# A change to a kernel

A Trainium2 kernel in raw Bass. Each change is traced through the code before it is run; then its result is given, and at the end why.

## The inputs

From the reference program:

~~~python
D_MODEL = 1024
BATCH = 1
SEQ = 1024
DEPTH = 1
DA_HEADS = 4
DA_HEAD_DIM = 64
DA_V_DIM = 2 * DA_HEAD_DIM
DA_QK_WIDTH = DA_HEADS * 2 * DA_HEAD_DIM
DA_WIDTH = DA_HEADS * DA_V_DIM
Q_BLOCK = 128
HB_HEADS = 4
HB_HEAD_DIM = 64
HB_WIDTH = HB_HEADS * HB_HEAD_DIM
MAX_NEG_LOGIT = 80.0
GC_HEADS = 4
GC_KEY_DIM = 32
GC_VAL_DIM = 64
GC_KEY_WIDTH = GC_HEADS * GC_KEY_DIM
GC_WIDTH = GC_HEADS * GC_VAL_DIM
GC_GATE_RANK = 16
GC_GATE_NORMALIZER = 16.0
CHUNK = 64
N_BRANCH = 3
D_FF = 4 * D_MODEL
N_MOD = 6
EPS = 1e-6
IN_SIZES = (DA_QK_WIDTH, DA_QK_WIDTH, DA_WIDTH,
            HB_WIDTH, HB_WIDTH, HB_WIDTH, HB_WIDTH, HB_WIDTH,
            GC_KEY_WIDTH, GC_KEY_WIDTH, GC_WIDTH, GC_WIDTH,
            GC_GATE_RANK, GC_GATE_RANK,
            N_BRANCH * D_MODEL)
D_IN = (2 * DA_QK_WIDTH + DA_WIDTH + 5 * HB_WIDTH + 2 * GC_KEY_WIDTH + 2 * GC_WIDTH
        + 2 * GC_GATE_RANK + N_BRANCH * D_MODEL)
DEPTH_2 = 2
HEAD_DIM = 64
ROPE_THETA = 500000.0
GRID_W = 64
def setup_inputs(seed=0):
    out = dict(first_inputs(seed))
    for name, value in second_inputs(seed + 1).items():
        if name != "x":
            out[name + "_2"] = value
    return out
def setup_inputs(seed=0):
    import zlib
    import numpy as np
    out = dict(_drawn_inputs(seed))
    spreads = {}
    factors = {'diff_subln_g': 4.325,
     'hgrn_norm_g': 4.165,
     'gla_gate_b': 4.848,
     'gla_norm_g': 4.706,
     'norm_mix_2': 2.85,
     'even_gmlp_norm_2': 4.384,
     'even_b_spatial_2': 4.292,
     'odd_cq_norm_2': 8.0,
     'odd_ckv_norm_2': 8.0,
     'odd_dq_norm_2': 8.0,
     'odd_dk_norm_2': 8.0,
     'final_norm_2': 2.837}
    for name, (base, spread) in spreads.items():
        noise = np.random.default_rng([zlib.crc32(name.encode()), seed]).standard_normal(out[name].shape)
        drawn = base * np.exp(spread * noise) if base else spread * noise
        out[name] = __import__('jax').numpy.asarray(drawn.astype(out[name].dtype))
    for name, factor in factors.items():
        out[name] = (out[name] * factor).astype(out[name].dtype)
    return out
~~~

## The kernel

This version passes the check below. Parts that the changes do not touch are left out, as marked.

~~~python
import concourse.bass as bass
from concourse import mybir
from concourse.alu_op_type import AluOpType as ALU
from contextlib import ExitStack
import numpy as np
F32 = mybir.dt.float32
F32R = mybir.dt.float32r
U32 = mybir.dt.uint32
U8 = mybir.dt.uint8
ACT = mybir.ActivationFunctionType
AX = mybir.AxisListType
P = 128
S = 1024
D = 1024
NT = S // P
KD = D // P
HALF = 512
# ... lines 18 to 30 left out
    def sb(self, name, shape, dt=F32):
        return self.ctx.enter_context(self.nc.sbuf_tensor(f"{self.name}_{name}", shape, dt))
# ... lines 33 to 47 left out
        self.start, self.per, self.base = self.n, per, i * per
# ... lines 49 to 67 left out
    def wait(self, eng, g, i=0, per=0):
# ... lines 69 to 152 left out
def norm_stage(nc, m, name, src, gain, scale=None, shift=None, keep=None, turned=True, ahead=None):
    with Stage(nc, name) as st:
# ... lines 155 to 161 left out
        par_in, squared, mean_in, root, dve_done, h_ready, h_free, turned_up, tp_free, stored, kept, stepped = (
# ... lines 163 to 256 left out
class Attention:
    def __init__(self, st, units, maps, scale, bias=None):
        self.units, self.maps, self.scale, self.bias = units, maps, scale, bias
        self.n_sc = 2 * maps
        self.S = st.ps("scores", [P, 4, HALF])
        self.TP = st.ps("turned", [P, NT, P])
# ... lines 263 to 269 left out
        (self.scored, self.s_free, self.shifted, self.exped, self.mixed, self.turned_p, self.tp_free,
         self.sc_free, self.evacuated, self.pv_done, self.out_done) = (
            st.sem(x) for x in ("scored", "s_free", "shifted", "exped", "mixed", "turned_p", "tp_free",
# ... lines 273 to 285 left out
    def pe(self, pe, i, queries, keys, values, ident):
        U, M = self.units, self.maps
        for u in range(-1, U + 1):
            if u + 1 < U:
                for mp in range(M):
                    n = (u + 1) * M + mp
                    pe.wait_ge(self.s_free, i * (U * M) + (n + 1))
# ... lines 293 to 295 left out
                    pe.matmul(self.S[:, b + 1, :], q, k[:, HALF:S], start=True, stop=True).then_inc(self.scored, 1)
            if 0 <= u < U:
                pe.wait_ge(self.mixed if M == 2 else self.exped, i * U + (u + 1))
                pe.wait_ge(self.tp_free, i * U + (u + 1))
# ... lines 300 to 303 left out
            if u >= 1:
                w = u - 1
                v = values(w)
                pe.wait_ge(self.evacuated, i * U + (w + 1))
                pe.wait_ge(self.out_done, i * U + (w + 1))
# ... lines 309 to 312 left out
    def act(self, act, i):
        U, M = self.units, self.maps
        for u in range(-1, U):
            if u + 1 < U:
                for mp in range(M):
                    n = (u + 1) * M + mp
                    act.wait_ge(self.shifted, i * (U * M) + (n + 1))
                    sc = self.sc[:, n % self.n_sc, :]
                    nm, rs = self.nm[:, n % self.n_sc:n % self.n_sc + 1], n % (4 * M)
                    if self.bias is not None:
                        act.activation(sc, sc, ACT.Exp, bias=nm, scale=-1.0,
                                       accum_out=self.rs[:, rs:rs + 1]).then_inc(self.exped, 1)
                    else:
                        act.activation(sc, self.score_view(n), ACT.Exp, bias=nm, scale=self.scale,
                                       accum_out=self.rs[:, rs:rs + 1]).then_inc(self.exped, 1)
                        act.wait_ge(self.exped, i * (U * M) + (n + 1))
                        act.nop().then_inc(self.s_free, 1)
            if u >= 0:
                act.wait_ge(self.turned_p, i * U + (u + 1))
                act.nop().then_inc(self.sc_free, 1)
                act.wait_ge(self.out_done, i * U + (u + 1))
                act.activation(self.pT[:, u % 2, :, :], self.TP[:, :, :], ACT.Copy).then_inc(self.evacuated, 1)
                act.wait_ge(self.evacuated, i * U + (u + 1))
                act.nop().then_inc(self.tp_free, 1)
    def dve_steps(self):
        U, M = self.units, self.maps
        return U * M * (0 if self.bias is not None else 1) + U * (2 if M == 2 else 0) + U
    def dve(self, dve, i, step, out, bias=None, minus_lam=None):
        U, M = self.units, self.maps
        for u in range(-1, U + 1):
            if u + 1 < U:
                dve.wait_ge(self.sc_free, i * U + (u + 2))
                for mp in range(M):
                    n = (u + 1) * M + mp
                    dve.wait_ge(self.scored, i * (U * M) + (n + 1))
                    nm = self.nm[:, n % self.n_sc:n % self.n_sc + 1]
                    if self.bias is not None:
                        dve.memset(self.wait_taker[:], 0.0)
                        dve.tensor_tensor_reduce(out=self.sc[:, n % self.n_sc, :], in0=self.score_view(n),
                                                 in1=bias(u + 1), scale=-self.scale, scalar=-LOWEST,
                                                 op0=ALU.add, op1=ALU.min, accum_out=nm).then_inc(self.shifted, 1)
                        dve.wait_ge(self.shifted, i * (U * M) + (n + 1))
                        dve.nop().then_inc(self.s_free, 1)
                    else:
                        step(dve.tensor_reduce(nm, self.score_view(n), AX.X, ALU.max, negate=True))
                        dve.tensor_scalar(nm, nm, self.scale, None, ALU.mult).then_inc(self.shifted, 1)
            if M == 2 and 0 <= u < U:
                n = u * M
                dve.wait_ge(self.exped, i * (U * M) + (n + 2))
# ... lines 362 to 366 left out
            if u >= 1:
                w = u - 1
                dve.wait_ge(self.pv_done, i * U + (w + 1))
# ... lines 370 to 379 left out
def turn_over(pe, psum, src, ident, done, free, tiles=range(KD)):
# ... lines 381 to 386 left out
def take_turned(act, psum, dst, done, free, tiles=range(KD)):
    ks = slice(tiles[0], tiles[-1] + 1)
    for t in range(NT):
        act.wait_ge(done, t + 1)
        act.activation(dst[:, ks, t * P:(t + 1) * P], psum[:, t % 2, ks, :], ACT.Copy).then_inc(free, 1)
def gemm_stage(nc, m, kind):
    with Stage(nc, f"{kind}_gemm") as st:
# ... lines 394 to 403 left out
        A, TP = st.ps("acc", [P, 4, HALF]), st.ps("tp", [P, 2, HALF])
        (par_in, h_split, w_split, done, x_in, x_ready, xt_done, y_in, root_in, root, stepped) = (
            st.sem(s_) for s_ in ("par_in", "h_split", "w_split", "done", "x_in", "x_ready", "xt_done", "y_in",
                                  "root_in", "root", "stepped"))
# ... lines 408 to 484 left out
        def _(act):
            for n in range(N + 1):
                if n < N:
# ... lines 488 to 491 left out
                    act.activation(x[:, n % 3, 0:WIDE], A[:, n % 4, 0:WIDE], ACT.Copy).then_inc(x_in, 1)
# ... lines 493 to 495 left out
                if n >= 1:
# ... lines 497 to 500 left out
                    act.activation(y[:, i % 2, :, :], TP[:, i % 2, 0:NB * P].rearrange("p (j n) -> p j n", n=P),
                                   ACT.Copy).then_inc(y_in, 1)
        @block.vector
        def _(dve):
# ... lines 505 to 510 left out
            for q in range(4):
                toks = slice(q * 2 * P, (q + 1) * 2 * P)
                split(step, dve, m["hT"][:, :, toks], h_high[:, :, toks], h_low[:, :, toks]).then_inc(h_split, 1)
# ... lines 514 to 544 left out
def odd_gemm_stage(nc, m):
    with Stage(nc, "odd_gemm") as st:
# ... lines 547 to 561 left out
        A, TP, CT = st.ps("acc", [P, 4, HALF]), st.ps("tp", [P, 2, HALF]), st.ps("ct", [P, 2, HALF])
# ... lines 563 to 658 left out
        def _(act):
            def cast_h(q):
                toks = slice(q * 2 * P, (q + 1) * 2 * P)
                act.activation(h_high[:, :, toks], m["hT"][:, :, toks], ACT.Copy).then_inc(h_cast, 1)
            def cast_w(s_):
# ... lines 664 to 669 left out
                act.activation(w_of(w_high, s_, s_ % 2), w_of(buf, s_, slots[s_]), ACT.Copy).then_inc(w_cast, 1)
# ... lines 671 to 675 left out
            for t in range(NT):
                act.wait_ge(low_done, t + 1)
                act.activation(low[:, t, :], A[:, t % 4, 0:LOW], ACT.Copy).then_inc(low_in, 1)
            m["ring"].release(act)
            cast_w(2)
            for n in range(N + 1):
                if n < N:
# ... lines 683 to 686 left out
                    act.activation(x[:, n % 3, :], A[:, (NT + n) % 4, 0:WIDE], ACT.Copy).then_inc(x_in, 1)
# ... lines 688 to 692 left out
                if 4 <= n < 7:
                    act.wait_ge(ct_done, n - 3)
                    act.activation(c_high[:, n - 4, :], CT[:, :, :].rearrange("p a n -> p (a n)"), ACT.Copy).then_inc(ct_in, 1)
                if n >= 1:
# ... lines 697 to 700 left out
                    act.activation(y[:, i % 2, :, :], TP[:, i % 2, 0:NB * P].rearrange("p (j n) -> p j n", n=P),
                                   ACT.Copy).then_inc(y_in, 1)
        @block.vector
        def _(dve):
# ... lines 705 to 708 left out
                dve.tensor_tensor(h_low[:, :, toks], m["hT"][:, :, toks], h_high[:, :, toks].bitcast(F32), ALU.subtract)\
                   .then_inc(h_split, 1)
            def low_w(s_):
                dve.wait_ge(w_cast, s_ + 1)
                dve.tensor_tensor(w_of(buf_r, s_, slots[s_]), w_of(buf, s_, slots[s_]),
                                  w_of(w_high, s_, s_ % 2).bitcast(F32), ALU.subtract).then_inc(w_split, 1)
# ... lines 715 to 736 left out
            dve.tensor_tensor(ckv, ckv, gckv[:, :].unsqueeze(1).to_broadcast([P, NT, KR]), ALU.mult).then_inc(low_ready, 1)
# ... lines 738 to 742 left out
            for n in range(N):
# ... lines 744 to 750 left out
                if 4 < n <= 7:
                    dve.wait_ge(ct_in, n - 4)
                    dve.tensor_tensor(c_low[:, n - 5, :], CT[:, :, :].rearrange("p a n -> p (a n)"),
                                      c_high[:, n - 5, :].bitcast(F32), ALU.subtract).then_inc(ct_used, 1)
# ... lines 755 to 767 left out
def mla_gemm_stage(nc, m):
    with Stage(nc, "mla_gemm") as st:
        G, W, WH, RO = 4, 96, 320, 32
# ... lines 771 to 779 left out
        A, TP = st.ps("acc", [P, 4, HALF]), st.ps("tp", [P, 2, 2 * G, P])
        w_in, par_in, w_cast, w_split, done, x_in, x_ready, xt_done, y_in, stepped = (
# ... lines 782 to 835 left out
        def _(act):
            act.wait_ge(w_in, 16)
            act.activation(w_high[:, :, :], w[:, :, :], ACT.Copy).then_inc(w_cast, 1)
            for n in range(N + 1):
# ... lines 840 to 851 left out
                if n >= 1:
# ... lines 853 to 856 left out
                    act.activation(y[:, i % 2, :, :], TP[0:W, i % 2, :, :], ACT.Copy).then_inc(y_in, 1)
        @block.vector
        def _(dve):
            step = Steps(dve, stepped)
            dve.wait_ge(w_cast, 1)
            dve.tensor_tensor(w_low[:, :, :], w[:, :, :], w_high[:, :, :].bitcast(F32), ALU.subtract).then_inc(w_split, 1)
# ... lines 863 to 872 left out
def heads_stage(nc, m, kind):
    with Stage(nc, kind) as st:
# ... lines 875 to 893 left out
        TP = st.ps("turned", [P, 2, 4, P])
        OR = st.ps("outs", [P, 2, HALF])
        (table_in, high, low, scored, shifted, exped, t_done, ev_act, ev_dve, inverse, wide, r_done, r_in, pv_done,
         normed) = (
            st.sem(x) for x in ("table_in", "high", "low", "scored", "shifted", "exped", "t_done", "ev_act", "ev_dve",
# ... lines 899 to 930 left out
        def _(pe):
            for n in range(-1, N + 1):
                if n + 1 < N:
# ... lines 934 to 937 left out
                    if n >= 0:
                        pe.wait_ge(shifted, 2 * (n + 1))
# ... lines 940 to 961 left out
                def turn(hd):
                    u = 2 * n + hd
                    pe.wait_ge(exped, u + 1)
# ... lines 965 to 995 left out
        def _(act):
            def take(u):
# ... lines 998 to 1000 left out
                act.activation(pT[:, u % 3, 0:4, :], TP[:, 0, :, :], ACT.Copy).then_inc(ev_act, 1)
            def exp(u):
                act.wait_ge(shifted, u + 1)
                act.activation(sc[:, u % 3, :], sc[:, u % 3, :], ACT.Exp, bias=nm[:, u % 4:u % 4 + 1], scale=-1.0,
                               accum_out=rs[:, u % 8:u % 8 + 1]).then_inc(exped, 1)
            for n in range(-1, N + 1):
                if n == -1 or (n % NT == 5 and n // NT + 1 < PAIRS):
# ... lines 1008 to 1011 left out
                    act.activation(qk_high[(slice(None), p % 2) + rest], qk[(slice(None), p % 2) + rest], ACT.Copy).then_inc(high, 1)
# ... lines 1013 to 1018 left out
                if 0 <= n < N:
# ... lines 1020 to 1023 left out
                    act.activation(rib[:, n % 2, :].rearrange("p (h c) -> p h c", h=2),
                                   ri[:, c:c + 2].unsqueeze(2).to_broadcast([P, 2, 64]), ACT.Copy).then_inc(wide, 1)
                if n + 1 < N:
                    exp(2 * n + 3)
                if n >= 1 and n % 2 == 0:
# ... lines 1029 to 1032 left out
                    act.activation(rsb[:], OR[:, g % 2, 2 * P:4 * P], ACT.Copy).then_inc(r_in, 1)
        @block.vector
        def _(dve):
# ... lines 1036 to 1040 left out
            def shift(u):
# ... lines 1042 to 1046 left out
                dve.tensor_tensor_reduce(out=sc[:, u % 3, :],
                                         in0=SA[:, 2 * (u % 2):2 * (u % 2) + 2, :].rearrange("p a n -> p (a n)"),
                                         in1=table[:, c:c + S], scale=-scale, scalar=-LOWEST, op0=ALU.add, op1=ALU.min,
                                         accum_out=nm[:, u % 4:u % 4 + 1]).then_inc(shifted, 1)
            def take(u):
# ... lines 1052 to 1054 left out
                dve.tensor_copy(pT[:, u % 3, 4:8, :], TP[:, 1, :, :]).then_inc(ev_dve, 1)
            for n in range(-1, N + 1):
                if n == -1 or (n % NT == 6 and n // NT + 1 < PAIRS):
# ... lines 1058 to 1060 left out
                    dve.tensor_tensor(qk_low[of], qk[of], qk_high[of].bitcast(F32), ALU.subtract).then_inc(low, 1)
# ... lines 1062 to 1067 left out
                if 0 <= n < N:
                    dve.wait_ge(exped, 2 * n + 2)
# ... lines 1070 to 1078 left out
                    dve.tensor_tensor(m["hT"][:, K0 + p, o:o + 2 * P], OR[:, g % 2, 0:2 * P], rsb[:], ALU.mult)\
                       .then_inc(normed, 1)
def merge_stage(nc, m):
    with Stage(nc, "merge") as st:
# ... lines 1083 to 1088 left out
        U = st.ps("up", [P, 4, HALF])
        turned, taken, u_done, u_free, sig_done, stepped = (
            st.sem(x) for x in ("turned", "taken", "u_done", "u_free", "sig_done", "stepped"))
# ... lines 1092 to 1133 left out
        def _(dve):
            step = Steps(dve, stepped)
            for n in range(3 * N):
# ... lines 1137 to 1142 left out
                dve.tensor_tensor(to, sig[:, n % 3, :], U[:, n % 4, :], ALU.mult).then_inc(u_free, 1)
# ... lines 1144 to 1146 left out
def diff_gemm_stage(nc, m):
    with Stage(nc, "diff_gemm") as st:
# ... lines 1149 to 1154 left out
        A = st.ps("acc", [P, 4, HALF])
# ... lines 1156 to 1213 left out
        def _(act):
            def cast_h(q):
                toks = slice(q * 2 * P, (q + 1) * 2 * P)
                act.activation(h_high[:, :, toks], m["hT"][:, :, toks], ACT.Copy).then_inc(h_cast, 1)
            def cast_w(s_):
# ... lines 1219 to 1221 left out
                act.activation(flat(w_high, s_, s_ % 2), flat(buf, s_, s_ % RING), ACT.Copy).then_inc(w_cast, 1)
# ... lines 1223 to 1226 left out
            for n in range(N):
# ... lines 1228 to 1230 left out
                act.activation(x[:, n % KEEP, :], A[:, n % 4, :], ACT.Copy).then_inc(x_in, 1)
# ... lines 1232 to 1236 left out
        def _(dve):
# ... lines 1238 to 1240 left out
                dve.tensor_tensor(h_low[:, :, toks], m["hT"][:, :, toks], h_high[:, :, toks].bitcast(F32), ALU.subtract)\
                   .then_inc(h_split, 1)
            def low_w(s_):
                dve.wait_ge(w_cast, s_ + 1)
                dve.tensor_tensor(flat(buf_r, s_, s_ % RING), flat(buf, s_, s_ % RING),
                                  flat(w_high, s_, s_ % 2).bitcast(F32), ALU.subtract).then_inc(w_split, 1)
# ... lines 1247 to 1252 left out
def diff_stage(nc, m):
    with Stage(nc, "diff") as st:
# ... lines 1255 to 1267 left out
        TP = st.ps("turned", [P, 2, 4, P])
        O = st.ps("outs", [P, 2, HALF])
        (par_in, v_in, high, low, scored, shifted, exped, mixed, t_done, ev, pv_done, normed, root_in, root, stepped) = (
            st.sem(x) for x in ("par_in", "v_in", "high", "low", "scored", "shifted", "exped", "mixed", "t_done", "ev",
# ... lines 1272 to 1276 left out
        def _(sp):
            def load(h):
# ... lines 1279 to 1282 left out
                if h >= 2:
                    sp.wait_ge(shifted, 2 * NT * (h - 1))
# ... lines 1285 to 1295 left out
        def _(pe):
            for n in range(-1, N + 2):
                if n + 1 < N:
# ... lines 1299 to 1302 left out
                    if n >= 0:
                        pe.wait_ge(shifted, 2 * (n + 1))
# ... lines 1305 to 1337 left out
        def _(act):
            act.wait_ge(root_in, 1)
            act.activation(lam[:, 0:2], lam[:, 0:2], ACT.Exp).then_inc(root, 1)
            def exp(u):
                act.wait_ge(shifted, u + 1)
                act.activation(sc[:, u % 4, :], sc[:, u % 4, :], ACT.Exp, bias=nm[:, u % 4:u % 4 + 1], scale=-1.0,
                               accum_out=rs[:, u % 8:u % 8 + 1]).then_inc(exped, 1)
            for n in range(-1, N + 1):
                if n == -1 or (n < N and n % NT == 5 and n // NT + 1 < H):
# ... lines 1347 to 1350 left out
                    act.activation(qk_high[:, h % 2, :, :], qk[:, h % 2, :, :], ACT.Copy).then_inc(high, 1)
                if n >= 1:
                    w = n - 1
                    for half in range(2):
# ... lines 1355 to 1357 left out
                        act.activation(pT[:, w % 2, 4 * half:4 * half + 4, :], TP[:, half, :, :], ACT.Copy).then_inc(ev, 1)
# ... lines 1359 to 1364 left out
        def _(dve):
# ... lines 1366 to 1372 left out
            dve.tensor_reduce(lam[:, 0:2], lprod[:, :, :], AX.X, ALU.add).then_inc(root_in, 1)
# ... lines 1374 to 1376 left out
            def shift(u):
# ... lines 1378 to 1386 left out
                dve.tensor_tensor_reduce(out=sc[:, u % 4, :],
                                         in0=SA[:, 2 * (u % 2):2 * (u % 2) + 2, :].rearrange("p a n -> p (a n)"),
                                         in1=table[:, h % 2, c:c + S], scale=-0.125, scalar=-LOWEST, op0=ALU.add,
                                         op1=ALU.min, accum_out=nm[:, u % 4:u % 4 + 1]).then_inc(shifted, 1)
            for n in range(-1, N + 2):
                if n == -1 or (n < N and n % NT == 6 and n // NT + 1 < H):
                    h = n // NT + 1
                    dve.wait_ge(high, h + 1)
                    dve.tensor_tensor(qk_low[:, h % 2, :, :], qk[:, h % 2, :, :],
                                      qk_high[:, h % 2, :, :].bitcast(F32), ALU.subtract).then_inc(low, 1)
# ... lines 1397 to 1399 left out
                if 0 <= n < N:
                    dve.wait_ge(exped, 2 * n + 2)
# ... lines 1402 to 1427 left out
def out_norm_stage(nc, m, name, src, gain, gate=None, scale=None, shift=None, turned=range(KD), keep=None, ahead=None):
    with Stage(nc, name) as st:
# ... lines 1430 to 1439 left out
        TP, Y, TH = st.ps("tp", [P, 2, KD, P]), st.ps("y_ps", [P, 2, HALF]), st.ps("th", [P, KD, P])
# ... lines 1441 to 1525 left out
        def _(act):
# ... lines 1527 to 1541 left out
            for t in range(NT + 2):
                if t + 1 < NT:
                    take_o(t + 1)
                if t >= 2:
                    act.wait_ge(h_turned, t - 1)
                    act.activation(m["hT"][:, :, toks(t - 2)], TH[:, :, :], ACT.Copy).then_inc(h_taken, 1)
# ... lines 1548 to 1554 left out
        def _(dve):
# ... lines 1556 to 1559 left out
                    ins = dve.tensor_tensor(o_low[:, ks, toks(t)], m["hT"][:, ks, toks(t)],
                                            o_high[:, t % 2, ks, :].bitcast(F32), ALU.subtract)
# ... lines 1562 to 1565 left out
            def add(t, half):
# ... lines 1567 to 1576 left out
                if gate is not None:
                    dve.tensor_tensor(h[:, t % 2, cols], Y[:, half, :], gt[:, cols], ALU.mult).then_inc(y_free, 1)
# ... lines 1579 to 1581 left out
                else:
                    dve.tensor_tensor(x[:, t % KEEP, cols], x[:, t % KEEP, cols], Y[:, half, :], ALU.add).then_inc(y_free, 1)
# ... lines 1584 to 1586 left out
            for half in range(2):
                for j in range(2):
                    dve.wait_ge(w_cast, 2 * half + j + 1)
                    dve.tensor_tensor(piece(buf_r, half, slots[half], j), piece(buf, half, slots[half], j),
                                      piece(w_high, half, half, j).bitcast(F32), ALU.subtract).then_inc(w_split, 1)
# ... lines 1592 to 1620 left out
def mlp_stage(nc, m):
    with Stage(nc, "mlp") as st:
# ... lines 1623 to 1634 left out
        Z, Y = st.ps("z", [P, 4, HALF]), st.ps("y_ps", [P, 4, HALF])
        x_in, h_split, w_split, z_done, z_free, r_free, u_in, y_done, y_free, stepped, added, stored = (
# ... lines 1637 to 1691 left out
        def _(dve):
            step = Steps(dve, stepped)
            start(dve, r_free)
            split(step, dve, m["hT"][:, :, :], h_high, h_low[:, :, :]).then_inc(h_split, 1)
# ... lines 1696 to 1698 left out
            def turn(i, more):
# ... lines 1700 to 1710 left out
                for n in range(NY):
# ... lines 1712 to 1714 left out
                    dve.tensor_tensor(y[:, n % 2, :], Y[:, n % 4, :], gt[:, cols], ALU.mult).then_inc(y_free, 1)
# ... lines 1716 to 1726 left out
def spatial_stage(nc, m):
    with Stage(nc, "spatial") as st:
# ... lines 1729 to 1734 left out
        Z = st.ps("z_ps", [P, 4, HALF])
        M = st.ps("mixed", [P, 2, HALF])
        par_in, z_done, z_free, root_in, root, v_ready, mixed, gated, stepped = (
# ... lines 1738 to 1772 left out
        def _(dve):
# ... lines 1774 to 1782 left out
            dve.tensor_tensor(z[:, :, W2:2 * W2], z[:, :, W2:2 * W2],
                              gn[:, :].unsqueeze(1).to_broadcast([P, NT, W2]), ALU.mult).then_inc(v_ready, 1)
# ... lines 1785 to 1790 left out
def scans_stage(nc, m):
    MAX_NEG_LOGIT = 80.0
    with Stage(nc, "scans") as st:
# ... lines 1794 to 1816 left out
        A, B, G = st.ps("A", [P, 4, HALF]), st.ps("B", [P, 2, HALF]), st.ps("G", [P, 2, HALF])
# ... lines 1818 to 1885 left out
        def _(pool):
            for s_, (what, x, j, t) in enumerate(STAGED):
# ... lines 1888 to 1891 left out
                rows = slice(t * P, (t + 1) * P)
# ... lines 1893 to 2014 left out
        def _(act):
            step = Steps(act, acted)
            taken = [0]
            def drain(to):
                while taken[0] < min(to, len(TILES)):
# ... lines 2020 to 2027 left out
                    else:
# ... lines 2029 to 2033 left out
                        act.activation(stg[:, s_ % KEEP, 0:width], src, ACT.Copy).then_inc(bg_out, 1)
                    taken[0] += 1
            act.wait_ge(lb_in, 1)
            act.activation(lb[:], lbx[:], ACT.Exp).then_inc(lb_in, 1)
            for n in range(8):
                act.wait_ge(t_done, n + 1)
                j, hh = n // 2, slice((n % 2) * HALF, (n % 2 + 1) * HALF)
                if j < 2:
                    act.activation(T[:, 0, j, hh], A[:, n % 4, :], ACT.Copy).then_inc(t_in, 1)
                else:
                    act.activation(KQ[0:16, j - 2, hh], A[0:16, n % 4, :], ACT.Copy).then_inc(t_in, 1)
            m["ring"].release(act)
            for t in range(NT):
# ... lines 2047 to 2050 left out
                act.activation(stg[:, t % KEEP, 0:256], B[:, t % 2, 256:512], ACT.Copy).then_inc(n_in, 1)
            m["ring"].release(act)
            for u in range(3):
# ... lines 2054 to 2078 left out
                if not gla:
                    act.wait_ge(neg_k, u)
                    act.activation(Tu[:, 1:3, :], Tu[:, 1:3, :], ACT.Exp, scale=-1.0).then_inc(keys, 1)
                act.wait_ge(spans, u + 1)
                step(act.activation(E[:, :, :], E[:, :, :], ACT.Exp))
                act.activation(dec[:, :, :], dec[:, :, :], ACT.Exp).then_inc(spans_e, 1)
                drain(q1)
                for d in range(2):
                    act.wait_ge(kt_turned, 2 * u + d + 1)
                    act.activation(KQ[:, d, :], A[:, 2 * d:2 * d + 2, :].rearrange("p a n -> p (a n)"), ACT.Copy)\
                       .then_inc(kn_in, 1)
                step(act.activation(E[:, :, :], c[:, :, :], ACT.Exp))
                act.nop().then_inc(qe_exp, 1)
                drain(upto(point(u, "kv")))
                for lv in range(1, LEVELS):
                    for d in range(2):
                        act.wait_ge(x_ready, 2 * (u * (LEVELS - 1) + lv - 1) + d + 1)
                        act.activation(E[:, d, :], E[:, d, :], ACT.Exp).then_inc(x_exp, 1)
# ... lines 2097 to 2111 left out
        def _(dve):
            step = Steps(dve, stepped)
# ... lines 2114 to 2116 left out
            dve.tensor_tensor(lbx[:], lbx[:], lbx[:], ALU.subtract).then_inc(lb_in, 1)
# ... lines 2118 to 2120 left out
            step(dve.tensor_tensor(lb[:], lb[:], lb[:], ALU.subtract))
            step(dve.tensor_scalar(om[:], lb[:], -1.0, 1.0, ALU.mult, ALU.add))
            for u in range(3):
# ... lines 2124 to 2145 left out
                if not gla:
                    step(dve.scalar_tensor_tensor(KQ[:, :, :], z, 0.0, KQ[:, :, :], ALU.min, ALU.add))
                    step(dve.tensor_tensor(KQ[:, :, :], KQ[:, :, :], E[:, :, :], ALU.subtract))
                    dve.scalar_tensor_tensor(z, z, 0.0, E[:, :, :], ALU.max, ALU.add).then_inc(neg_k, 1)
                    la = KQ
                else:
                    step(dve.scalar_tensor_tensor(E[:, :, :], z, 0.0, E[:, :, :], ALU.min, ALU.subtract))
# ... lines 2153 to 2157 left out
                for d in range(2):
                    dve.tensor_copy(dec[:, d, :].unsqueeze(2), tops[d])
                    last = dve.tensor_tensor(chunks(E[:, d, :]), tops[d].to_broadcast([P, NC, P]), chunks(c[:, d, :]),
                                             ALU.subtract)
# ... lines 2162 to 2170 left out
                for d in range(2):
# ... lines 2172 to 2175 left out
                    mine = own[0 if gla else 1][:, :].unsqueeze(1)
                    if gla:
                        lo, hi = ((slice(0, 4), slice(1, 5)), (slice(0, 3), slice(5, 8))) if d == 0 else \
                            ((slice(1, 4), slice(0, 3)), (slice(0, 4), slice(3, 7)))
                        for (src, dst_), ps in ((lo, B[:, :, :]), (hi, A[:, 2 * d:2 * d + 2, :])):
                            last = dve.tensor_tensor(s_[:, dst_, :], quarter(ps)[:, src, :],
                                                     mine.to_broadcast([P, src.stop - src.start, W]), ALU.mult)
                    else:
                        src, dst_ = (slice(0, NC - 1), slice(1, NC)) if d == 0 else (slice(1, NC), slice(0, NC - 1))
                        last = dve.tensor_tensor(s_[:, dst_, :], B8[:, src, :], mine.to_broadcast([P, NC - 1, W]), ALU.mult)
# ... lines 2186 to 2192 left out
                dve.tensor_tensor(E[:, :, :], E[:, :, :], Tu[:, 0, :].unsqueeze(1).to_broadcast([P, 2, S]), ALU.mult)\
# ... lines 2194 to 2205 left out
                def exponents(lv, d):
                    size = 1 << lv
                    nb, hs = S // size, size // 2
                    shape = [P, nb, hs]
                    cf, cb = halves(c[:, 0, :], size), halves(c[:, 1, :], size)
                    rf = cf[0][:, :, hs - 1:hs].to_broadcast(shape)
                    rb = cb[1][:, :, 0:1].to_broadcast(shape)
                    x = halves(E[:, d, :], size)
                    if d == 0:
                        dve.tensor_tensor(x[0], rf, cf[0], ALU.subtract)
                        dve.tensor_tensor(x[1], rb, cb[1], ALU.subtract).then_inc(x_ready, 1)
                    else:
                        dve.tensor_tensor(x[0], cb[0], rb, ALU.subtract)
                        dve.tensor_tensor(x[1], cf[1], rf, ALU.subtract).then_inc(x_ready, 1)
                def select(lv, pair):
                    for h in range(2 * pair, 2 * pair + 2):
# ... lines 2222 to 2228 left out
                        else:
                            dve.copy_predicated(to, masks[:, lv, :].unsqueeze(1).to_broadcast([P, NC, P]), src)\
# ... lines 2231 to 2268 left out
                step(dve.tensor_reduce(s2, sqg, AX.X, ALU.add))
# ... lines 2270 to 2273 left out
                step(dve.reciprocal(s2, s2))
                step(dve.tensor_tensor(sqg, sqg, s2.unsqueeze(3).to_broadcast([P, NT, H, 64]), ALU.mult))
                dve.tensor_tensor(dst.rearrange("p t (g c) -> p t g c", c=64), sqg,
                                  gn[0 if gla else 1][:, :].unsqueeze(1).unsqueeze(1).to_broadcast([P, NT, H, 64]),
                                  ALU.mult).then_inc(out_done, 1)
                dve.wait_ge(out_done, u + 1)
def moe_stage(nc, m, layer):
    with Stage(nc, f"moe{layer}") as st:
        NE, CAP, EJ, K4 = 16, P, 4, 4
# ... lines 2283 to 2292 stand in the diff
        sg, a, aT = st.sb("sg", [P, 2, HALF]), st.sb("a", [P, 2, HALF]), st.sb("aT", [P, 2, K4, P])
        y = st.sb("y", [P, 2, D])
# ... lines 2295 to 2311 stand in the diff
            sp.dma_start(wr[:].rearrange("p k n -> p (k n)"), (m["w_router_0"], m["w_router_1"])[layer]).then_inc(wr_in, 16)
            m["ring"].feed(sp)
        @block.gpsimd
        def _(pool):
            pool.wait_ge(sel_in, 1)
            def take_wait(n):
                pool.tensor_tensor(taker[:, n:n + 1], zero[:], zero[:], ALU.add)
            pool.memset(zero[:], 0.0).then_inc(zeroed, 1)
            pool.wait_ge(zeroed, 1)
            def gather(i, j):
# ... lines 2322 to 2325 left out
                pool.tensor_copy(row[:, r:r + 1], rows[:, bass.ds(at, 1)]).then_inc(row_moved, 1)
                pool.wait_ge(row_moved, at + 1)
# ... lines 2328 to 2335 left out
                    b = j % 2
                    if more or j + 3 < EJ:
                        gather(i, j + 3)
                    pool.wait_ge(y_in, i * (2 * EJ) + 2 * (j + 1))
                    take_wait(EJ + j)
                    pool.indirect_dma_start(m["x1"], bass.IndirectOffsetOnAxis(ap=row[:, j:j + 1], axis=0), y[:, b, :],
                                            None, compute_op=ALU.add).then_inc(added, 16)
                    pool.wait_ge(added, i * (16 * EJ) + 16 * (j + 1))
                    pool.nop().then_inc(y_gone, 1)
            per_turn(pool, TURNS, body)
# ... lines 2346 to 2363 stand in the diff
                if half == 0:
                    pe.wait_ge(xs_in[b], i * (16 * EJ // 2) + 16 * (j // 2 + 1))
                pe.wait_ge(tp_free, i * (2 * EJ) + 2 * j + half + 1)
                for k in range(4):
                    kk = 4 * half + k
                    ins = pe.transpose(TP[:, k, :], xs[:, b, kk * P:(kk + 1) * P], ids[:])
                ins.then_inc(xt_done, 1)
            def product(i, j, what, done, g):
                w = m["ring"].slot(g, KD, HALF)
                m["ring"].wait(pe, g, i, 3 * EJ)
# ... lines 2374 to 2383 left out
            product(0, 0, U, u_done, first + 1)
            turn_x(0, 1, 1)
            def body(i, more):
                g = first + 2
                for j in range(EJ):
# ... lines 2389 to 2395 left out
                    for k in range(K4):
                        ins = pe.transpose(AP_[:, k, :], a[:, j % 2, k * P:(k + 1) * P], ids[:])
                    ins.then_inc(at_done, 1)
                    if nxt:
                        product(i, j + 1, U, u_done, g + 1)
# ... lines 2401 to 2403 left out
                    w = m["ring"].slot(g, K4, D)
                    m["ring"].wait(pe, g, i, 3 * EJ)
                    g += 1
                    pe.wait_ge(at_in, i * EJ + (j + 1))
                    for half in range(2):
                        pe.wait_ge(y_free, i * (2 * EJ) + 2 * j + half + 1)
                        for k in range(K4):
                            ins = pe.matmul(Y[:, half, :], aT[:, j % 2, k, :], w[:, k, half * HALF:(half + 1) * HALF],
                                            start=k == 0, stop=k == K4 - 1)
                        ins.then_inc(y_done, 1)
# ... lines 2414 to 2423 stand in the diff
            def take_x(i, j, half):
                n = 2 * j + half
                act.wait_ge(xt_done, i * (2 * EJ) + n + 1)
                act.activation(xT[:, j % 2, 4 * half:4 * half + 4, :], TP[:, :, :], ACT.Copy).then_inc(xt_in, 1)
                act.wait_ge(xt_in, i * (2 * EJ) + n + 1)
                act.nop().then_inc(tp_free, 1)
            def gate(i, j):
                act.wait_ge(g_done, i * EJ + (j + 1))
                m["ring"].release(act)
# ... lines 2433 to 2443 left out
            def body(i, more):
                for j in range(EJ):
# ... lines 2446 to 2451 left out
                    act.activation(aT[:, j % 2, :, :], AP_[:, :, :], ACT.Copy).then_inc(at_in, 1)
                    act.wait_ge(at_in, i * EJ + (j + 1))
                    act.nop().then_inc(at_free, 1)
                    if nxt:
                        up(i, j + 1)
                    if after:
                        take_x(i, j + 2, 1)
                    act.wait_ge(y_done, i * (2 * EJ) + 2 * (j + 1))
                    m["ring"].release(act)
            per_turn(act, TURNS, body)
# ... lines 2462 to 2476 stand in the diff
                step(dve.max(vals[:, c8], work[:]))
# ... lines 2478 to 2487 stand in the diff
                dve.wait_ge(sg_in, i * EJ + (j + 1))
                dve.wait_ge(u_done, i * EJ + (j + 1))
                dve.tensor_tensor(a[:, j % 2, :], sg[:, j % 2, :], U[:, j % 2, :], ALU.mult).then_inc(a_in, 1)
                dve.wait_ge(a_in, i * EJ + (j + 1))
                dve.nop().then_inc(gu_free, 1)
                dve.nop().then_inc(sg_free, 1)
            gated(0, 0)
            def body(i, more):
                for j in range(EJ):
# ... lines 2497 to 2499 left out
                    for half in range(2):
                        n = 2 * j + half
                        dve.wait_ge(y_done, i * (2 * EJ) + n + 1)
                        dve.tensor_scalar(y[:, j % 2, half * HALF:(half + 1) * HALF], Y[:, half, :],
                                          gates[:, bass.ds(EJ * i + j, 1)], None, ALU.mult).then_inc(y_in, 1)
# ... lines 2505 to 2507 left out
def build_program(nc, m, out):
    with ExitStack() as ctx:
        m["mod"] = nc.dram_tensor("mod_rows", (P, 6 * D), F32, kind="Internal").ap()
        m["x1"] = nc.dram_tensor("x_rows", (S, D), F32, kind="Internal").ap()
        m["qkT"] = nc.dram_tensor("qk_turned", (22, P, S), F32, kind="Internal").ap()
        m["v"] = nc.dram_tensor("v_rows", (S, 768), F32, kind="Internal").ap()
        m["gs"] = nc.dram_tensor("gate_rows", (S, HALF), F32, kind="Internal").ap()
        m["gates"] = nc.dram_tensor("branch_gates", (S, 3 * D), F32, kind="Internal").ap()
        m["h"] = nc.dram_tensor("h_rows", (S, D), F32, kind="Internal").ap()
        m["ring"] = Ring(nc, ctx, m["w_all"])
        m["hT"], m["hT_r"] = twin_buffer(nc, ctx, "hT", [P, KD, S])
# ... lines 2519 to 2568 left out
    for half in range(2):
# ... lines 2570 to 2603 left out
def constants():
# ... lines 2605 to 2611 left out
    idx = np.arange(P)
    masks = [idx[:, None] == idx[None, :]]
    for l in range(1, 8):
        size = 1 << l
        same = idx[:, None] // size == idx[None, :] // size
        masks.append(same & (idx[:, None] // (size // 2) != idx[None, :] // (size // 2)))
    c["levels"] = np.stack(masks, 1).astype(np.float32).reshape(P, 8 * P)
    restart = np.ones((P, S), np.float32)
    restart[:, ::P] = 0
    c["restart"] = restart
    c["own64"] = (idx[:, None] // 64 == np.arange(128)[None, :] // 64).astype(np.float32)
    c["own32"] = (idx[:, None] // 32 == np.arange(256)[None, :] // 64).astype(np.float32)
    pos = np.arange(S)
    for name, p_, half, theta in (("even", pos, 8, 500000.0), ("mla", pos, 16, 500000.0),
                                  ("row", pos // 64, 16, 10000.0), ("col", pos % 64, 16, 10000.0)):
# ... lines 2627 to 2671 left out
def kernel(**inputs):
# ... lines 2673 to 2679 left out
    out = nc.dram_tensor("out", (1, S, D), F32, kind="ExternalOutput").ap()
# ... lines 2681 to 2683 left out
~~~

## The check

Each version is built for the chip and then run in the instruction-level simulator with its race detector on. The run must end, and the outputs must be finite and agree with the reference within bounds. A version can fail by a data race, a semaphore race, a deadlock, NaN or inf, wrong values, a read of memory that it has not written, or a refusal by the build. The simulator fills memory that was never written with NaN and refuses most reads of bytes that still belong to an earlier tile. The race detector takes semaphore waits and drains, with what follows from them, as order. Queue order serves between TensorE's matmuls and transposes, except in the row-tile case below; on another engine it does not order a compute instruction's write after an earlier compute instruction's read, whatever the distance. It also counts as data races, when nothing orders them, two engines on one PSUM bank and 32-partition quadrant, reads included; two matmuls from different row tiles of one tiling mode into one bank and quadrant; and two Pool instructions in which different Q7 cores both read or both write the same 16 partitions, the cores being counted from each operand's start partition. A wait on an engine's compute instruction covers its earlier compute instructions. Most reads of SBUF or PSUM bytes last written under another tensor's name are refused, padding included.

## Change 1, to the kernel above

~~~diff
--- before.py
+++ after.py
@@ -2283,10 +2283,13 @@
         TURNS = NE // EJ
         first = m["ring"].take(3 * NE)
         wr = st.sb("wr", [P, KD, NE])
-        aff = st.sb("aff", [P, NT, NE])
+        lt = st.sb("lt", [NE, S])
+        ex, aff = st.sb("ex", [P, NT, NE]), st.sb("aff", [P, NT // 2, 2 * 32])
         mx = st.sb("mx", [P, NT])
-        work = st.sb("work", [NE, S])
-        vals, idx, idxf = st.sb("vals", [NE, CAP]), st.sb("idx", [NE, CAP], U32), st.sb("idxf", [NE, CAP])
+        work = st.sb("work", [64, HALF])
+        vals, idx = st.sb("vals", [64, CAP]), st.sb("idx", [64, CAP], U32)
+        best = st.sb("best", [64, 2, CAP])
+        sel, first_wins = st.sb("sel", [P, 4, NE]), st.sb("first_wins", [P, NE])
         gates, rows = st.sb("gates", [P, NE]), st.sb("rows", [P, NE], U32)
         row = st.sb("row", [P, EJ], U32)
         xs, xT = st.sb("xs", [P, 2, D]), st.sb("xT", [P, 2, KD, P])
@@ -2295,17 +2298,17 @@
         taker, zero, zeroed = st.sb("taker", [P, 2 * EJ]), st.sb("zero", [P, 1]), st.sem("zeroed")
         TP, AP_ = st.ps("xt_ps", [P, 4, P]), st.ps("at_ps", [P, 4, P])
         G, U, Y = st.ps("g_ps", [P, 2, HALF]), st.ps("u_ps", [P, 2, HALF]), st.ps("y_ps", [P, 2, HALF])
-        (wr_in, logits, shifted, exped, aff_in, aff_T, work_in, topped, sel_T, sel_in, stepped, row_in, row_moved,
+        (wr_in, logits, lt_in, lt_turned, shifted, exped, aff_in, aff_T, work_in, topped, sel_T, sel_in, stepped, row_in, row_moved,
          xt_done, xt_in, tp_free, g_done, u_done, gu_free, sg_in, sg_free, a_in, at_done, at_in, at_free, y_done, y_free, y_in,
          added, y_gone) = (
             st.sem(x) for x in (
-                "wr_in", "logits", "shifted", "exped", "aff_in", "aff_T", "work_in", "topped", "sel_T", "sel_in",
+                "wr_in", "logits", "lt_in", "lt_turned", "shifted", "exped", "aff_in", "aff_T", "work_in", "topped", "sel_T", "sel_in",
                 "stepped", "row_in", "row_moved", "xt_done", "xt_in", "tp_free", "g_done", "u_done", "gu_free", "sg_in",
                 "sg_free", "a_in", "at_done", "at_in", "at_free", "y_done", "y_free", "y_in", "added", "y_gone"))
         xs_in = [st.sem(f"xs_in{b}") for b in range(2)]
         block = st.block()
         L = G[:, 0, 0:NT * NE].rearrange("p (t e) -> p t e", e=NE)
-        GU = U[0:NE, :, :].rearrange("p a n -> p (a n)")
+        second = slice(32, 32 + NE)
         ids = m["ident"]
         @block.sync
         def _(sp):
@@ -2346,18 +2349,25 @@
         @block.tensor
         def _(pe):
             pe.wait_ge(wr_in, 16)
+            for half in range(2):
+                for k in range(KD):
+                    ins = pe.matmul(U[0:NE, half, :], wr[:, k, :], m["hT"][:, k, half * HALF:(half + 1) * HALF],
+                                    start=k == 0, stop=k == KD - 1)
+                ins.then_inc(logits, 1)
             for t in range(NT):
-                for k in range(KD):
-                    ins = pe.matmul(L[:, t, :], m["hT"][:, k, t * P:(t + 1) * P], wr[:, k, :], start=k == 0,
-                                    stop=k == KD - 1)
-            ins.then_inc(logits, 1)
+                if t % 4 == 0:
+                    pe.wait_ge(lt_in, t // 4 + 1)
+                ins = pe.transpose(L[:, t, :], lt[:, t * P:(t + 1) * P], ids[0:NE, 0:NE])
+            ins.then_inc(lt_turned, 1)
             pe.wait_ge(aff_in, 1)
-            for t in range(NT):
-                ins = pe.transpose(GU[:, t * P:(t + 1) * P], aff[:, t, :], ids[:])
+            for t in range(NT // 2):
+                ins = pe.transpose(Y[0:64, 0, t * P:(t + 1) * P], aff[:, t, :], ids[:])
             ins.then_inc(aff_T, 1)
             pe.wait_ge(topped, 1)
-            pe.transpose(TP[:, 0, 0:NE], vals[:, :], ids[0:NE, 0:NE])
-            pe.transpose(TP[:, 1, 0:NE], idxf[:, :], ids[0:NE, 0:NE]).then_inc(sel_T, 1)
+            for n in range(2):
+                pe.transpose(TP[:, n, 0:NE], best[0:NE, n, :], ids[0:NE, 0:NE])
+                ins = pe.transpose(AP_[:, n, 0:NE], best[second, n, :], ids[second, second])
+            ins.then_inc(sel_T, 1)
             pe.wait_ge(sel_in, 1)
             def turn_x(i, j, half):
                 b = j % 2
@@ -2414,10 +2424,13 @@
             per_turn(pe, TURNS, body)
         @block.scalar
         def _(act):
+            for half in range(2):
+                act.wait_ge(logits, half + 1)
+                act.activation(lt[:, half * HALF:(half + 1) * HALF], U[0:NE, half, :], ACT.Copy).then_inc(lt_in, 1)
             act.wait_ge(shifted, 1)
-            act.activation(aff[:, :, :], aff[:, :, :], ACT.Exp).then_inc(exped, 1)
+            act.activation(ex[:, :, :], ex[:, :, :], ACT.Exp).then_inc(exped, 1)
             act.wait_ge(aff_T, 1)
-            act.activation(work[:], GU, ACT.Copy).then_inc(work_in, 1)
+            act.activation(work[:], Y[0:64, 0, :], ACT.Copy).then_inc(work_in, 1)
             act.wait_ge(sel_in, 1)
             act.nop().then_inc(tp_free, 1)
             act.nop().then_inc(at_free, 1)
@@ -2462,15 +2475,21 @@
         @block.vector
         def _(dve):
             step = Steps(dve, stepped)
-            dve.wait_ge(logits, 1)
+            step(dve.memset(aff[:, :, :], 0.0))
+            dve.wait_ge(lt_turned, 1)
             step(dve.tensor_reduce(mx[:], L, AX.X, ALU.max))
-            dve.tensor_tensor(aff[:, :, :], L, mx[:, :].unsqueeze(2).to_broadcast([P, NT, NE]), ALU.subtract)\
+            dve.tensor_tensor(ex[:, :, :], L, mx[:, :].unsqueeze(2).to_broadcast([P, NT, NE]), ALU.subtract)\
                .then_inc(shifted, 1)
             dve.wait_ge(exped, 1)
-            step(dve.tensor_reduce(mx[:], aff[:, :, :], AX.X, ALU.add))
+            step(dve.tensor_reduce(mx[:], ex[:, :, :], AX.X, ALU.add))
             step(dve.reciprocal(mx[:], mx[:]))
-            dve.tensor_tensor(aff[:, :, :], aff[:, :, :], mx[:, :].unsqueeze(2).to_broadcast([P, NT, NE]), ALU.mult)\
-               .then_inc(aff_in, 1)
+            for n in range(2):
+                tiles = slice(n * NT // 2, (n + 1) * NT // 2)
+                ins = dve.tensor_tensor(aff[:, :, 32 * n:32 * n + NE], ex[:, tiles, :],
+                                        mx[:, tiles].unsqueeze(2).to_broadcast([P, NT // 2, NE]), ALU.mult)
+                if n == 0:
+                    step(ins)
+            ins.then_inc(aff_in, 1)
             dve.wait_ge(work_in, 1)
             for r in range(CAP // 8):
                 c8 = slice(8 * r, 8 * r + 8)
@@ -2478,10 +2497,20 @@
                 step(dve.max_index(idx[:, c8], vals[:, c8], work[:]))
                 if r + 1 < CAP // 8:
                     step(dve.match_replace(work[:], vals[:, c8], work[:], -1.0))
-            dve.tensor_copy(idxf[:], idx[:]).then_inc(topped, 1)
+            dve.tensor_copy(best[0:NE, 0, :], vals[0:NE, :])
+            dve.tensor_copy(best[0:NE, 1, :], idx[0:NE, :])
+            dve.tensor_copy(best[second, 0, :], vals[second, ::-1])
+            step(dve.tensor_copy(best[second, 1, :], idx[second, ::-1]))
+            dve.tensor_scalar(best[second, 1, :], best[second, 1, :], float(HALF), None, ALU.add).then_inc(topped, 1)
             dve.wait_ge(sel_T, 1)
-            dve.tensor_copy(gates[:], TP[:, 0, 0:NE])
-            dve.tensor_copy(rows[:], TP[:, 1, 0:NE]).then_inc(sel_in, 1)
+            dve.tensor_copy(sel[:, 0:2, :], TP[:, 0:2, 0:NE])
+            step(dve.tensor_copy(sel[:, 2:4, :], AP_[:, 0:2, 0:NE]))
+            dve.tensor_tensor(gates[:], sel[:, 0, :], sel[:, 2, :], ALU.max)
+            dve.tensor_tensor(first_wins[:], sel[:, 0, :], sel[:, 2, :], ALU.is_ge)
+            step(dve.tensor_tensor(sel[:, 1, :], sel[:, 1, :], sel[:, 3, :], ALU.subtract))
+            step(dve.tensor_tensor(sel[:, 1, :], sel[:, 1, :], first_wins[:], ALU.mult))
+            step(dve.tensor_tensor(sel[:, 1, :], sel[:, 1, :], sel[:, 3, :], ALU.add))
+            dve.tensor_copy(rows[:], sel[:, 1, :]).then_inc(sel_in, 1)
             dve.wait_ge(sel_in, 1)
             start(dve, gu_free, sg_free, y_free)
             def gated(i, j):
~~~

### Trace

1. The hunks in order.
 - Buffers: `aff` becomes [128, 4, 64]. New ones are `lt` [16, 1024], `ex`, `best` [64, 2, 128], `sel` and `first_wins`. `work` becomes [64, 512], `vals` and `idx` get 64 rows, and `idxf` goes.
 - Semaphores and views: `lt_in` and `lt_turned` are added, at the same place in both lists. `GU` goes and `second = slice(32, 48)` arrives.
 - PE: the router product is turned over into U, `lt` is transposed into L (bank G0), `aff` is transposed into Y bank 0, and `best` into TP and AP_.
 - ACT: two copies U -> `lt`, Exp on `ex`, and a copy Y -> `work`.
 - DVE: a memset of `aff`, the softmax through `ex`, two scaled writes into `aff`, the `best` packing, and a merge that gives `gates` and `rows`.

2. Space. Added per partition: 4096 + 512 + 1024 + 2048 + 1024 + 256 + 64 = 9024 bytes. Removed: 512 + 4096 + 512 = 5120. Growth is 3904 bytes; the total cannot be formed, since ring and stage lines are left out. PSUM stays at 1 + 1 + 2 + 2 + 2 = 8 banks.

3. Router product. For half 0, eight matmuls with K=128, M=16, N=512 write `U[0:NE, 0, :]`, one 2 KiB bank; half 1 writes the other bank. Each group starts with `start=k == 0` in its own bank, so neither clears the other's bits. `logits` reaches 1, then 2. ACT waits `logits, half + 1` and reads bank `half`. Does ACT reading half 0 meet PE writing half 1? These are different banks, so there is no collision.

4. Turning back. PE waits `lt_in` >= 1 at t=0 and >= 2 at t=4. t=0..3 read `lt` columns 0..511, t=4..7 read 512..1023, and each range is written by the matching ACT copy. The output is `L[:, t, :]`, [128, 16], in G0. ACT may still be reading U1 during t=0..3, again another bank. All eight transposes come from partition 0, one row tile. fp32 transposes into disjoint columns do not accumulate, so clearing bits loses no data. DVE waits `lt_turned` 1, raised by t=7; the Trainium skill's TensorE page has matmuls complete in program order, so L is whole.

5. `aff` padding. Columns 16..31 and 48..63 are never written by the softmax; are they NaN in the transpose? `step(dve.memset(aff[:, :, :], 0.0))` covers all 4 x 64 columns and is waited on before the rest. The memset is now DVE's first access in the stage, without a wait. The stage entry lines are left out; `sp.dma_start(wr[:]...` likewise writes stage SBUF with no wait printed before it. No printed line shows a race here.

6. Softmax. `mx` is read by the subtraction that raises `shifted`; ACT follows and raises `exped`. The sum that rewrites `mx` comes after `exped`, so the old read is finished. For n=0, tiles 0..3 go to columns 0..15; for n=1, tiles 4..7 go to columns 32..47. Shapes [128, 4, 16] agree on all operands. `aff_in` on n=1 covers n=0, which was also stepped.

7. Transposing `aff`. t=0..3 give [64, 128] into `Y[0:64, 0, t*128:...]`, 512 columns, exactly one bank. Row e holds tokens 0..511 and row 32+e holds 512..1023: column t*128+p is token t*128+p, or that plus 512. ACT copies after `aff_T`, and `work` is fully written. Y is next written by the expert products under `y_free`, which DVE starts only after `sel_in`.

8. Selection. Sixteen rounds of `max`, `max_index`, `match_replace` run on 64 rows of 512, giving 128 values per half in falling order. Could 128 per half be too few? At most 128 of the overall best 128 lie in one half, so no. Padding rows hold zeros, 128 of which become -1; the results are finite and never read after the rounds.

9. Packing. `best[0:NE]` takes vals and idx as they stand. `best[second]` takes `vals[second, ::-1]`, [16, 128] with step -1. Each copy has one input and its output in the same quadrant, so no two-input quadrant clause applies. Is a backward step legal? The Trainium skill's VectorE page lists step ±1 as an accepted access for a faster mode, so the engine takes it. How the slice is lowered is not printed. The offset add on `best[second, 1, :]` is in place, after a step on the last copy; that wait covers the earlier three. `topped` follows.

10. Moving `best` to tokens. The TP transposes read partitions 0..15 with `ids[0:NE, 0:NE]`. The AP_ ones read 32..47 with `ids[second, second]`, both operands starting at 32 and the block a true identity. These are row tiles 0 and 32; do they meet in one bank and quadrant? TP [128, 4, 128] and AP_ [128, 4, 128] are 2 KiB each, one bank apiece, and the tiles write different ones. `sel_T` is on the last instruction, and completion in program order covers the rest.

11. Are TP and AP_ overwritten before DVE reads them? `tp_free` and `at_free` are first raised by ACT after `act.wait_ge(sel_in, 1)`, and PE itself waits `sel_in`. `sel_in` is on the `rows` copy, after both reads.

12. Merge. With a falling and b rising, max(a_i, b_(127-i)) over 128 positions is the top 128 of the union. Position 0 compares the first half's best with the second's 128th; position 64 compares the 65th with the 64th; position 127 the 128th with the best. `first_wins` uses the same pair, so (i0 - i1)*w + i1 is the winner's index, integers below 1024, exact in fp32. No row repeats, so the scatter-add has unique indices. Order within an expert changes, but gate and row move together.

13. Ordering in the merge. The step on the AP_ copy covers the TP copy. `gates` and `first_wins` read planes 0 and 2; the subtraction writes plane 1, which neither reads. Its step also covers the write of `first_wins` before the product. The product and the add are each stepped before `rows`. Pool reads `rows` after `sel_in`, and DVE waits `sel_in` before using `gates`.

14. Waits. PE needs `lt_in` from ACT, ACT needs `logits` from PE; then `lt_turned`, `shifted`, `exped`, `aff_in`, `aff_T`, `work_in`, `topped`, `sel_T`, `sel_in` form a chain with no back edge. Each new semaphore has one incrementing engine.

15. Weighing. No fault follows from the printed lines. The riskiest access is the pair of row-tiled `best` transposes, closed by AP_ being a separate bank released only after `sel_in`. What remains is the reversed slice and the unseen space total. The forecast is that the version passes.

Verdict before the run: it passes the check (chance of passing: 87 in 100).

### Result

The version passed the check. It also gave the right result on a Trainium2 chip.

## Why change 1 passed

A near version failed with a data race:

~~~text
PsumBankConflict: PSUM bank conflict (core 0): PE WRITE(moe0_xt_ps) and the earlier PE WRITE(moe0_xt_ps) both use PSUM bank 0, partitions 0-31, and nothing orders them: the earlier instruction is PE instruction #10901 and engine PE is only synchronized with PE instructions through #10900. PSUM collision: two Tensor Engine matmuls from different row tiles (stationary operands at SBUF partitions 0 and 32, tiling mode 32x128) write the same PSUM bank quadrant (partitions 0-127 and 0-127) without ordering. The PE array runs different row tiles of one tiling mode concurrently; on trn2 this is NRT error 1004 (PSUM_COLLISION) at 4 or more fp32 columns per matmul and silently wrong sums at 1-2 colum [cut]
~~~

From that version to this one:

~~~diff
--- before.py
+++ after.py
@@ -2367,5 +2367,5 @@
             for n in range(2):
                 pe.transpose(TP[:, n, 0:NE], best[0:NE, n, :], ids[0:NE, 0:NE])
-                ins = pe.transpose(TP[:, 2 + n, 0:NE], best[second, n, :], ids[second, second])
+                ins = pe.transpose(AP_[:, n, 0:NE], best[second, n, :], ids[second, second])
             ins.then_inc(sel_T, 1)
             pe.wait_ge(sel_in, 1)
@@ -2504,5 +2504,6 @@
             dve.tensor_scalar(best[second, 1, :], best[second, 1, :], float(HALF), None, ALU.add).then_inc(topped, 1)
             dve.wait_ge(sel_T, 1)
-            step(dve.tensor_copy(sel[:, :, :], TP[:, :, 0:NE]))
+            dve.tensor_copy(sel[:, 0:2, :], TP[:, 0:2, 0:NE])
+            step(dve.tensor_copy(sel[:, 2:4, :], AP_[:, 0:2, 0:NE]))
             dve.tensor_tensor(gates[:], sel[:, 0, :], sel[:, 2, :], ALU.max)
             dve.tensor_tensor(first_wins[:], sel[:, 0, :], sel[:, 2, :], ALU.is_ge)
~~~

The place closest to breaking is the pair of row tiles in the transposes of `best`. `best[0:NE, n, :]` starts at SBUF partition 0 and `best[second, n, :]` at 32, so the stationary operands sit in different row tiles, and both outputs span partitions 0-127.

In the near version the second pair wrote `TP[:, 2 + n, 0:NE]`. `TP` is [128, 4, 128] in fp32, 4 x 128 x 4 = 2048 bytes per partition, one whole bank, so all four transposes landed in one bank. The message names this: two PE writes to `moe0_xt_ps`, "stationary operands at SBUF partitions 0 and 32, tiling mode 32x128", same bank and quadrants, unordered. Disjoint columns do not help, and PE queue order does not serve across row tiles.

The rule stands in the message and in the Trainium skill's PSUM page: different row tiles may not access one PSUM bank at the same time.

The line that keeps this version right is `ins = pe.transpose(AP_[:, n, 0:NE], best[second, n, :], ids[second, second])`: `AP_` is a bank of its own, and the DVE reads are split to match, `TP[:, 0:2, 0:NE]` and `AP_[:, 0:2, 0:NE]`. The two transposes left in each bank come from one row tile.

The trace in hindsight. Step 10 decided it: row tiles 0 and 32 write "one bank apiece", and 4 x 128 x 4 = 2048 bytes confirms that. Steps 11 and 15 rightly hold the two banks until `sel_in`.

Step 8 is false in one count: `if r + 1 < CAP // 8:` leaves `match_replace` out of the last of the sixteen rounds, so its fifteen runs turn at most 15 x 8 = 120 elements of a row into -1, not 128. Nothing after the rounds reads the padding rows, so the verdict does not depend on it. Recounted: 9024 - 5120 = 3904 bytes of growth, 8 PSUM banks, and the pairing of position 127 with 0.

Step 2's total and step 5's stage entry rest on left-out lines; step 9's reversed slice was left open in its lowering. The pass settles that the build accepts the space and the slice, and that the memset at entry raises no report; the right chip result covers the values.

To carry over. When TensorE transposes or matmuls of one tiling mode take operands from different start partitions (here 0 and 32) and nothing orders them, check that their outputs go to different PSUM banks or quadrants, since disjoint columns of one bank and queue order do not separate row tiles.
